# A change to a kernel

A Trainium2 kernel in raw Bass. Each change is traced through the code before it is run; then its result is given, and at the end why.

## The inputs

From the reference program:

~~~python
D_MODEL = 1024
BATCH = 1
SEQ = 512
DEPTH = 2
N_A_LAYERS = DEPTH // 2
N_B_LAYERS = DEPTH - N_A_LAYERS
SSM_GROUP = 16
SSM_GROUPS = D_MODEL // SSM_GROUP
SSM_STATE = 64
SSM_CHUNK = 128
DT_MIN = 1e-3
DT_MAX = 1e-1
HEAD_DIM = 64
N_HEADS = D_MODEL // HEAD_DIM
N_KV_HEADS = N_HEADS // 4
GQA_GROUP = N_HEADS // N_KV_HEADS
WINDOW = 128
ATTN_BLOCK = 128
ROPE_THETA = 500000.0
ROT_DIM = HEAD_DIM // 4
D_FF = 4 * D_MODEL
PLE_DIM = 256
RMS_EPS = 1e-6
NEG_INF = -1e30
RET_HEADS = 8
RET_DK = 64
RET_DV = 128
RET_CHUNK = 128
CONV_W = 1024
CONV_K = 3
MLA_HEADS = 8
MLA_NOPE = 128
MLA_ROPE = 64
MLA_DV = 128
Q_LORA = 384
KV_LORA = 256
ROPE_BASE = 10000.0
EPS = 1e-6
N_EVEN = (DEPTH + 1) // 2
N_ODD = DEPTH // 2
RET_QK = RET_HEADS * RET_DK
RET_V = RET_HEADS * RET_DV
EVEN_SPLITS = (RET_QK, RET_QK, RET_V, RET_V, CONV_W, CONV_W, CONV_W, CONV_W)
EVEN_IN = sum(EVEN_SPLITS)
EVEN_MIX = RET_V + CONV_W
MLA_QK = MLA_NOPE + MLA_ROPE
MLA_V = MLA_HEADS * MLA_DV
def setup_inputs(seed=0):
    out = dict(first_inputs(seed))
    for name, value in second_inputs(seed + 1).items():
        if name != "x":
            out[name + "_2"] = value
    return out
def setup_inputs(seed=0):
    import zlib
    import numpy as np
    out = dict(_drawn_inputs(seed))
    spreads = {}
    factors = {'norm_mix': 3.442,
     'ssm_lambda_re': 8.0,
     'kv_norm': 5.161,
     'attn_sinks': 3.323,
     'norm_ple': 8.0,
     'post_norm_2': 2.852,
     'even_conv_b_2': 8.0,
     'ret_gn_2': 5.016,
     'q_a_norm_2': 8.0,
     'kv_a_norm_2': 4.708}
    for name, (base, spread) in spreads.items():
        noise = np.random.default_rng([zlib.crc32(name.encode()), seed]).standard_normal(out[name].shape)
        drawn = base * np.exp(spread * noise) if base else spread * noise
        out[name] = __import__('jax').numpy.asarray(drawn.astype(out[name].dtype))
    for name, factor in factors.items():
        out[name] = (out[name] * factor).astype(out[name].dtype)
    return out
~~~

## The kernel

This version passes the check below. Parts that the changes do not touch are left out, as marked.

~~~python
from contextlib import ExitStack
import numpy as np
import concourse.bass as bass
from concourse import mybir
F32 = mybir.dt.float32
FR = mybir.dt.float32r
I32 = mybir.dt.int32
ALU = mybir.AluOpType
ACT = mybir.ActivationFunctionType
AX_X = mybir.AxisListType.X
P = 128
TOK = 512
D = 1024
KT = D // P
# ... lines 15 to 19 left out
GR, GH, NST = 64, 16, 64
ST = P // GH
NC = TOK // ST
SG = 8
NSL = GR // SG
QUARTERS = 4
GQ = GR // QUARTERS
W8 = SG * P
HD, NKV, GQA, WIN = 64, 4, 4, 128
NB = TOK // P
RH, RDK = 8, 64
MH, MN, MR = 8, 128, 64
QL, KL = 384, 256
RING = 4
# ... lines 34 to 46 left out
S0, SEG0, OUT0, NSTR, SEGS = {}, {}, {}, {}, {}
# ... lines 48 to 57 left out
                  ("gate1", 8), ("even", 8), ("conv", 8), ("ret", 8), ("odd", 8), ("lat", 5), ("oo", 8)]:
    XT[_name] = _x
    _x += _n
# ... lines 61 to 67 stand in the diff
GC = {}
_c = 0
for _name, _n in [("mix1", 8), ("kvn", 8), ("mlp0", 8), ("mlp1", 8), ("ple0", 8), ("ple1", 8), ("fin", 8), ("pre0", 8), ("pre1", 8),
                  ("post0", 8), ("post1", 8), ("gn", 8), ("qa", 3), ("kva", 2), ("cw", 24), ("cb", 8), ("sink", 16)]:
    GC[_name] = slice(_c, _c + _n)
# ... lines 73 to 75 left out
ROUND = 12582912.0
# ... lines 77 to 82 left out
        self.eng, self.sem, self.n, self.at = eng, sem, 0, None
    def now(self):
        return self.n if self.at is None else self.n + self.at[0] * self.at[1]
    def link(self, ins):
        ins.then_inc(self.sem, 1)
        self.n += 1
        self.eng.wait_ge(self.sem, self.now())
# ... lines 90 to 94 left out
def program(nc, a):
    with ExitStack() as top:
        def sem(name):
            return top.enter_context(nc.semaphore(name))
        def area(stack, name, shape, dt=F32):
            return stack.enter_context(nc.sbuf_tensor(name, shape, dt))
        ps = top.enter_context(nc.psum_tensor("ps", [P, 8, 512], F32))
        NRM, SX, SY, SZ = 4, 5, 6, 7
        QB = (SZ, NRM)
        raw = area(top, "raw", [P, RING, D])
        cst = area(top, "cst", [P, NCC])
        gp = area(top, "gp", [P, NGC])
        with ExitStack() as s5:
            Wc = area(s5, "Wc", [P, GR, NC])
            Wsn = area(s5, "Wsn", [P, GR, NC])
# ... lines 110 to 114 left out
            bt = area(s5, "bt", [P, W8])
# ... lines 116 to 122 left out
            S = area(s5, "S", [P, GR, NC])
# ... lines 124 to 126 left out
            ET = area(s5, "ET", [P, SG, P])
            d16 = area(s5, "d16", [GH, D])
            tab = area(s5, "tab", [P, 26, GR])
            bC = area(s5, "bC", [P, 2, GR * GH])
            pwr = area(s5, "pwr", [P, ST + 1, GR])
            pwi = area(s5, "pwi", [P, ST + 1, GR])
# ... lines 133 to 137 left out
            G2 = area(s5, "G2", [P, SG, P])
            E2 = area(s5, "E2", [P, SG, P])
# ... lines 140 to 148 left out
        ev = area(main, "ev", [P, 2, TOK])
# ... lines 150 to 153 left out
        rstd = area(main, "rstd", [P, TOK])
        cols = area(main, "cols", [P, 64])
        def pair(stack, name, tiles=KT):
            X[name] = (area(stack, name + "h", [P, tiles, TOK], FR), area(stack, name + "l", [P, tiles, TOK], FR))
        pair(main, "A")
        with ExitStack() as st:
# ... lines 160 to 179 left out
            with ExitStack() as st2:
                ybuf = area(st2, "ybuf", [P, KT, TOK])
# ... lines 182 to 203 left out
        ybuf3 = sg3
# ... lines 205 to 208 left out
        evac = sem("evac")
        x_hi = sem("x_hi")
        x_lo = sem("x_lo")
        to_act = sem("to_act")
# ... lines 213 to 219 left out
        last_sq, tok_rc, nrm_bc = sem("last_sq"), sem("tok_rc"), sem("nrm_bc")
# ... lines 221 to 227 left out
        silu_done = sem("silu_done")
        dve_ch, act_ch = sem("dve_ch"), sem("act_ch")
        in_cst, in_lam, in_bc, in_x, in_d = sem("in_cst"), sem("in_lam"), sem("in_bc"), sem("in_x"), sem("in_d")
        in_h, in_p, in_pos, in_k = sem("in_h"), sem("in_p"), sem("in_pos"), sem("in_k")
        in_a1, in_rt, in_cm = sem("in_a1"), sem("in_rt"), sem("in_cm")
# ... lines 233 to 239 stand in the diff
        k_out = sem("k_out")
        kst_ready, t_zero, g_ready, y_ps, yg_ready, yt_ps = (sem(n) for n in ("kst_ready", "t_zero", "g_ready", "y_ps", "yg_ready", "yt_ps"))
        toep = [sem("toep0"), sem("toep1")]
# ... lines 243 to 246 left out
        def C(name):
            return cst[:, CC[name]]
        def gain(name, m):
            return gp[:, GC[name].start + m:GC[name].start + m + 1]
# ... lines 251 to 256 stand in the diff
        LAT_K = {"qb": 3, "kvb": 2}
        p_raw = tab[:, M8 - 16:M8, :].rearrange("p (k a) c -> p k (a c)", k=2)
        squares = (sq, cy)
        def over(x, axis, n):
# ... lines 261 to 263 left out
            return x.to_broadcast(shape)
        def by_group(x):
            return x.rearrange("p (g h) -> p g h", h=GH)
        def matrices(eng, ch, out, tr, pw, pi, first, x, z, gs, op):
            def pws(p):
                return over(p[:, first:first + ST, gs].rearrange("p r g -> p g r"), 3, GH)
            def mat(x):
                return over(x[:, gs, :], 2, ST)
            def cols4(x):
                return x.rearrange("p (g r h) -> p g r h", r=ST, h=GH)
            eng.tensor_tensor(cols4(out), pws(pw), mat(x), ALU.mult)
            last = eng.tensor_tensor(cols4(tr), pws(pi), mat(z), ALU.mult)
            if op is None:
                return last
            ch.link(last)
            return eng.tensor_tensor(out, out, tr, op)
        def toeplitz(eng, half, lags):
            eng.wait_ge(kst_ready, half + 1)
            eng.wait_ge(t_zero, 1)
            for t in lags:
                eng.dma_start(T[GH * (ST - 1 - t):P, half, GH * t:GH * (t + 1), :], kst[0:GH * (t + 1), half, :, :]).then_inc(toep[half], 16)
# ... lines 285 to 293 stand in the diff
        def stats(un, k):
            return cols[:, 8 * (un % SLOTS1) + 2 * k:8 * (un % SLOTS1) + 2 * k + 2]
# ... lines 296 to 298 left out
        MX, NG, SUM, RC = range(4)
        finpre, eps2 = cols[:, 0:KT], cols[:, KT:KT + 1]
        tok_std, tok_rstd = cols[:, 48:48 + NB], cols[:, 48 + NB:48 + 2 * NB]
# ... lines 302 to 305 left out
        def _(sp):
            sp.dma_start(lam[:, :, :], a["lam"]).then_inc(in_lam, 16)
            sp.dma_start(cst[:, :], a["cst"]).then_inc(in_cst, 16)
# ... lines 309 to 313 left out
            sp.dma_start(bC[:, :, :], a["bc"][:, 2:4, :]).then_inc(in_bc, 16)
# ... lines 315 to 321 left out
            for sl in range(NSL):
# ... lines 323 to 326 left out
                if sl == NSL - 2:
                    sp.wait_ge(e_ready, NSL)
# ... lines 329 to 334 left out
            sp.wait_ge(s_ready, NSL)
# ... lines 336 to 340 left out
            sp.wait_ge(y_ps, NSL)
# ... lines 342 to 379 left out
                    next_strip(i, r)
            single_strips(E0, E1)
            with sp.Fori(E1, NS // RING) as i:
                for r in range(RING):
                    next_strip(i, r)
            for m in range(KT):
                sp.wait_ge(fin, m + 1)
                sp.dma_start(a["out"][m, :, :], h[:, m, :]).then_inc(out_sem, 16)
            sp.wait_ge(out_sem, 16 * KT)
        @block.gpsimd
        def _(pool):
            def clear(first, last):
                for lag in range(first, last):
                    done = nc.gpsimd.memset(T[:, lag // ST, GH * (lag % ST):GH * (lag % ST + 1), :], 0.0)
# ... lines 394 to 398 left out
            clear(9, 2 * ST).then_inc(t_zero, 1)
# ... lines 400 to 408 left out
                nc.gpsimd.tensor_tensor(X["P"][1][:, k, :], p_raw[:, k, :], X["P"][0][:, k, :].bitcast(F32), ALU.subtract).then_inc(x_lo, 1)
            pool.wait_ge(g_ready, NSL)
            for r in range(1, RING):
                low_strip(0, r)
            with pool.Fori(1, NS // RING) as i:
                for r in range(RING):
                    low_strip(i, r)
        @block.scalar
        def _(act):
            ch = Chain(act, act_ch)
            got = [0]
            nrm = [0]
            xs = [0]
            def split_strip(t, seg, slot=None, turn=None):
                if slot is None:
                    slot, turn = t % RING, t // RING + 1
                act.wait_ge(raw_in[slot], 16 * turn)
                if not isinstance(seg, int) or seg > 0:
                    act.wait_ge(seg_done, seg)
                nc.scalar.activation(whi[:, slot, :], raw[:, slot, :], ACT.Copy).then_inc(hi_ready, 1)
# ... lines 429 to 437 left out
            def asked():
                got[0] += 1
                act.wait_ge(to_act, got[0])
            def high(dst, m, src, scale=None):
                if scale is None:
                    nc.scalar.activation(X[dst][0][:, m, :], src, ACT.Copy).then_inc(x_hi, 1)
                else:
                    nc.scalar.activation(X[dst][0][:, m, :], src, ACT.Copy, scale=scale).then_inc(x_hi, 1)
                xs[0] += 1
            def root(n, bias=eps):
                nrm[0] += 1
                act.wait_ge(nrm_ps, nrm[0])
                nc.scalar.activation(std[:, :], ps[:, NRM, :], ACT.Sqrt, bias=bias, scale=1.0 / n).then_inc(nrm_std, 1)
# ... lines 451 to 457 left out
            nc.scalar.activation(tab[:, 8, :], tab[:, 7, :], ACT.Sin, bias=C("halfpi"), scale=-1.0).then_inc(tabs, 1)
            act.wait_ge(in_x, 16)
            nc.scalar.activation(S[:, :, :], u[:, :, :], ACT.Square).then_inc(sq_x, 1)
            act.wait_ge(sq_x, 1)
            act.wait_ge(in_d, 32)
            def gains(sl):
                for g in range(sl * SG, (sl + 1) * SG):
                    last = nc.scalar.activation(u[:, g, :], u[:, g, :], ACT.Copy, scale=gch[:, g:g + 1])
                last.then_inc(u_gain, 1)
            def rotations(q):
                gs = slice(q * GQ, (q + 1) * GQ)
                act.wait_ge(turns, q + 1)
# ... lines 470 to 514 stand in the diff
            def gelu(half):
                pair, b = half // 2, half % 2
                act.wait_ge(y_ps, half + 1)
                if pair >= 2:
                    act.wait_ge(yt_ps, pair - 1)
                nc.scalar.activation(yt[:, pair % 2, :, 4 * b:4 * b + 4, :], ps[:, half % 4, :].rearrange("p (g t h) -> p t g h", g=4, t=ST),
                                     ACT.Gelu_apprx_tanh).then_inc(yg_ready, 1)
            def feature_highs(pair):
                act.wait_ge(yt_ps, pair + 1)
                nc.scalar.activation(X["B"][0][:, 2 * pair:2 * pair + 2, :].rearrange("p m (c t) -> p m c t", t=ST), features, ACT.Copy).then_inc(x_hi, 2)
                xs[0] += 2
            act.wait_ge(s_ready, NSL)
# ... lines 527 to 555 left out
            def mlp(layer):
                root(D)
                for kind, c in (("up", 0), ("up", 1), ("down", 0), ("up", 2), ("down", 1), ("up", 3), ("down", 2), ("down", 3)):
                    name = f"{kind}{layer}_{c}"
                    if kind == "up":
                        dst = X[HIDDEN[layer][c % 2]][0]
                        with act.Fori(0, 8 // RING) as i:
                            for j in range(RING):
# ... lines 564 to 566 left out
                                nc.scalar.activation(dst[:, RING * i + j, :], ev[:, 0, :], ACT.Square).then_inc(x_hi, 1)
# ... lines 568 to 617 left out
            def exp1(pair):
                asked()
                for un in (2 * pair, 2 * pair + 1):
                    for n in range(2):
                        last = nc.scalar.activation(sm1[:, un % SLOTS1, n, :], sm1[:, un % SLOTS1, n, :], ACT.Exp, bias=stats(un, NG)[:, n:n + 1],
                                                    scale=float(HD) ** -0.5, accum_out=stats(un, SUM)[:, n:n + 1])
# ... lines 624 to 667 left out
            def value(n, dst, m, bank=SZ):
                act.wait_ge(vt_ps, n + 1)
                nc.scalar.copy(dst[:, :, m * P:(m + 1) * P], ps[:, bank, :].rearrange("p (n d) -> p n d", n=NB)).then_inc(vt_done, 1)
# ... lines 671 to 675 left out
            for m in range(8):
                ahead("even", 16 + m)
                act.wait_ge(evac, E0 + 16 + m + 1)
                nc.scalar.activation(sgr[:, m, :], ev[:, m % 2, :], ACT.Silu).then_inc(silu_done, 1)
            def head_squares(hh):
                act.wait_ge(r_ps, hh + 1)
                nc.scalar.activation(sq[:, :], ps[:, (SZ, SY)[hh % 2], :], ACT.Square).then_inc(ssq_ready, 1)
# ... lines 683 to 702 left out
            act.wait_ge(seg_done, SEG0["eout"])
# ... lines 704 to 706 left out
            def post(name, ends):
                for m in range(KT):
                    for l in ((2 * m, 2 * m + 1) if name == "eout" else (m,)):
                        ahead(name, l)
                    if m < KT - 1:
                        act.wait_ge(evac, OUT0[name] + m + 1)
                        answer(nc.scalar.activation(sq[:, :], (ybuf if name == "eout" else ybuf3)[:, m, :], ACT.Square))
                nrm[0] += 1
                act.wait_ge(seg_done, SEG0[name] + ends * KT)
                act.wait_ge(ssq_ready, nrm[0] - (name == "oout"))
                nc.scalar.activation(sq[:, :], ps[:, (OUT0[name] + KT - 1) % RING, :], ACT.Square).then_inc(last_sq, 1)
                act.wait_ge(nrm_ps, nrm[0])
                nc.scalar.activation(tok_std, ps[:, SZ, 0:NB], ACT.Sqrt, bias=eps, scale=1.0 / D).then_inc(nrm_std, 1)
# ... lines 720 to 744 left out
            def exp3(un):
                n, q0 = (un % NB + 1) * P, 8 * (un % SLOTS)
                asked()
                answer(nc.scalar.activation(sm3[:, un % SLOTS, 0:n], sm3[:, un % SLOTS, 0:n], ACT.Exp, bias=cols[:, q0 + 1:q0 + 2],
                                            scale=MSCALE, accum_out=cols[:, q0 + 2:q0 + 3]))
# ... lines 750 to 754 left out
            for un in range(U3):
# ... lines 756 to 759 left out
                nc.scalar.copy(ev[:, un % 2, 0:n], ps[:, 2 + un % 2, 0:n]).then_inc(pt_ready, 1)
# ... lines 761 to 765 left out
                if un % NB == 2:
                    ahead("mgate", un // NB)
            gates(MH - 1)
            act.wait_ge(o_out, MH)
            high("C", MH - 1, sg[:, :])
            post("oout", 1)
            assert xs[0] == XT["oo"] + 8
        @block.tensor
        def _(pe):
            nrm = [0]
            def product(slot, k, bank, xh, xl, first, last):
                w = slice(k * P, (k + 1) * P)
                out = ps[:, bank, :]
# ... lines 779 to 781 left out
            def short_strip(name, l, per, k_tiles, x, xt, x0=0, banks=None):
                slot = (S0[name] + l) % RING
                pe.wait_ge(lo_ready, S0[name] + l + 1)
                for q in range(per):
                    o = OUT0[name] + per * l + q
                    bank = o % RING if banks is None else banks[q]
# ... lines 788 to 795 left out
            def transpose_inputs(sl):
                pe.wait_ge(e_ready, sl + 1)
                for half in range(2):
                    if sl:
                        pe.wait_ge(et_sb, 2 * sl - 1 + half)
                    for g in range(4):
                        last = nc.tensor.transpose(ps[:, 2 + half, g * P:(g + 1) * P], E[:, sl % 2, 4 * half + g, :], C("ident"))
                    last.then_inc(et_ps, 1)
# ... lines 804 to 809 left out
            for sl in range(NSL):
                pe.wait_ge(et_sb, 2 * sl + 2)
# ... lines 812 to 816 left out
                last.then_inc(v_ps, 1)
# ... lines 818 to 820 left out
                for g in range(SG):
                    gg = sl * SG + g
# ... lines 823 to 825 left out
            def outputs_of(pair):
                pe.wait_ge(g_ready, 2 * pair + 2)
                pe.wait_ge(s_ready, 2 * pair + 2)
                pe.wait_ge(toep[pair // 2], 16 * ST)
                if pair == 0:
                    pe.wait_ge(k_out, 2)
                for g in range(SG):
                    half = 2 * pair + g // 4
                    if g % 4 == 0 and half >= 4:
                        pe.wait_ge(yg_ready, half - 3)
                    outs = [ps[64 * b:64 * b + 64, half % 4, g % 4 * P:(g % 4 + 1) * P] for b in range(2)]
# ... lines 837 to 846 stand in the diff
                pe.wait_ge(yg_ready, 2 * pair + 2)
                if pair:
                    pe.wait_ge(x_lo, XT["y"] + 2 * pair)
                for t in range(ST):
                    last = nc.tensor.transpose(ps[:, SY + t // 4, t % 4 * P:(t % 4 + 1) * P], yt[:, pair % 2, t, :, :].rearrange("p g h -> p (g h)"), C("ident"))
# ... lines 852 to 862 left out
            def strip(name, l, j, x, xt, step=1, each=None):
                slot, bank = (S0[name] + j) % RING, (OUT0[name] + j) % RING
# ... lines 865 to 907 left out
            def norm(src=None, bank=NRM):
                nrm[0] += 1
                pe.wait_ge(ssq_ready, nrm[0])
                nc.tensor.matmul(ps[:, bank, :], C("ones"), acc[:, :] if src is None else src, start=True, stop=True).then_inc(nrm_ps, 1)
# ... lines 912 to 918 left out
            def token_norm(i):
# ... lines 920 to 923 left out
                nrm[0] += 1
                pe.wait_ge(ssq_ready, nrm[0])
                token_sums(acc, True, False)
                pe.wait_ge(last_sq, i + 1)
                token_sums(sq, False, True).then_inc(nrm_ps, 1)
                pe.wait_ge(tok_rc, i + 1)
                for j in range(NB):
                    last = nc.tensor.matmul(ps[:, SY, j * P:(j + 1) * P], tok_rstd[:, j:j + 1].to_broadcast([P, P]), C("ident"), start=True, stop=True)
                last.then_inc(nrm_bc, 1)
            def partners(src, bank, perm="perm2"):
                nc.tensor.matmul(ps[:, bank, :], C(perm), src, start=True, stop=True).then_inc(rope_ps, 1)
            def transposes(src, bank, n=NB):
                for k in range(n):
                    last = nc.tensor.transpose(ps[:, bank, k * P:(k + 1) * P], src[:, k * P:(k + 1) * P], C("ident"))
# ... lines 938 to 941 left out
            first_strips("kv", 3, "A", XT["kvq"])
# ... lines 943 to 986 left out
            def out_part(l, k):
                bank = QB[l] if l < 2 else (OUT0["wo"] + l) % RING
# ... lines 989 to 1005 left out
            for pair in range(PAIRS):
                m, half = 2 + (pair + 1) // 2, (pair + 1) % 2
# ... lines 1008 to 1023 left out
                        last = nc.tensor.transpose(ps[:, 2 + un % 2, k * P:(k + 1) * P], sm1[:, un % SLOTS1, k // 2, k % 2 * P:(k % 2 + 1) * P], C("ident"))
# ... lines 1025 to 1109 left out
            with pe.Fori(0, 2) as i:
                for j in range(8):
                    slot, bank = (S0["eout"] + j) % RING, (OUT0["eout"] + j // 2) % RING
# ... lines 1113 to 1178 left out
            strips("oout", "C", XT["oo"])
            token_norm(1)
        @block.vector
        def _(dve):
            ch = Chain(dve, dve_ch)
            V = nc.vector
            asks, given, nrm, norms = [0], [0], [0], [0]
# ... lines 1186 to 1188 left out
            dt, lr, th, y, r, mag, sn, cs, ar, ai, den, inv, nr, cr, ci, t1, t2, m8, tn = (
# ... lines 1190 to 1241 left out
            ch.link(V.tensor_scalar(sEi[:, :, :], pEi[:, :, :], C("nsgn"), None, ALU.mult))
# ... lines 1243 to 1245 left out
            def quarter(q):
                return slice(q * GQ, (q + 1) * GQ)
            def raw_angles(q):
# ... lines 1249 to 1254 stand in the diff
            def gc(x):
                return x.rearrange("p (g c) -> p g c", g=SG)
            def scan(sl):
                gs = slice(sl * SG, (sl + 1) * SG)
                dve.wait_ge(v_sb, sl + 1)
                dve.wait_ge(w_ready, QUARTERS * sl // NSL + 1)
                V.tensor_tensor(gc(z1[:, :]), Wc[:, gs, :], gc(vsb[:, :]), ALU.mult)
                dve.wait_ge(vp, 32 * (sl + 1))
                ch.link(V.tensor_tensor(gc(z2[:, :]), Wsn[:, gs, :], gc(vsw), ALU.mult))
                ch.link(V.tensor_tensor(z1[:, :], z1[:, :], z2[:, :], ALU.add))
                dve.wait_ge(d_ready, sl + 1)
                V.tensor_tensor_scan(z2[:, :], dec[:, :, :].rearrange("p g c -> p (g c)"), z1[:, :], 0.0, ALU.mult, ALU.add).then_inc(z_ready, 1)
            def turn_back(sl):
                gs = slice(sl * SG, (sl + 1) * SG)
# ... lines 1269 to 1272 left out
                V.tensor_tensor(S[:, gs, 1:NC], gc(z1[:, :])[:, :, 0:NC - 1], gc(z3[:, :])[:, :, 0:NC - 1], ALU.subtract).then_inc(s_ready, 1)
                dve.wait_ge(s_ready, sl + 1)
            def inputs(sl):
                gs = slice(sl * SG, (sl + 1) * SG)
                if sl:
                    dve.wait_ge(e_ready, sl)
                if sl >= 2:
                    dve.wait_ge(et_ps, 2 * sl - 2)
                    dve.wait_ge(e_used, sl - 1)
                matrices(V, ch, E[:, sl % 2, :, :].rearrange("p g n -> p (g n)"), bt[:, :], pEr, sEi, 0, b1, b2, gs, ALU.add).then_inc(e_ready, 1)
            def outputs(sl):
                if sl:
                    dve.wait_ge(g_ready, sl)
                if sl in (2, 3):
                    dve.wait_ge(e_used, NSL + sl - 3)
                elif sl >= 4:
                    dve.wait_ge(y_ps, 2 * (sl // 2 - 1))
# ... lines 1290 to 1297 stand in the diff
                V.tensor_tensor(u[:, gs, :], u[:, gs, :], over(ssum[:, 2, :], 1, SG), ALU.mult).then_inc(u_ready, 1)
            inputs(0)
            dve.wait_ge(ss_ps, 1)
            V.tensor_reduce(ssum[:, 0, :], ps[:, NRM, :].rearrange("p (g c) -> p c g", c=NC), AX_X, ALU.add).then_inc(ss_x, 1)
            ch.link(raw_angles(0))
# ... lines 1303 to 1309 stand in the diff
            V.memset(S[:, :, 0:1], 0.0)
            inputs(1)
# ... lines 1312 to 1314 left out
            scaled_inputs(1)
            def kernel_diagonal(b):
# ... lines 1317 to 1332 stand in the diff
                        ch.link(V.tensor_scalar(pwi[:, 1:, :], pwi[:, 1:, :], -1.0, None, ALU.mult))
                    outputs(sl + 2 - NSL)
                turn_back(sl)
                if sl == NSL - 1:
                    kernel_diagonal(1)
            def ask(ins):
                ins.then_inc(to_act, 1)
                asks[0] += 1
# ... lines 1341 to 1343 left out
            def out_ready(name, o, ends=1):
                dve.wait_ge(seg_done, SEG0[name] + ends * (o + 1))
            def bank(name, o):
                return ps[:, (OUT0[name] + o) % RING, :]
            def low(dst, m, src, g=None):
                xs[0] += 1
                dve.wait_ge(x_hi, xs[0])
                hi, lo = X[dst][0][:, m, :].bitcast(F32), X[dst][1][:, m, :]
                if g is None:
                    V.tensor_tensor(lo, src, hi, ALU.subtract).then_inc(x_lo, 1)
                else:
                    V.scalar_tensor_tensor(lo, src, g, hi, ALU.mult, ALU.subtract).then_inc(x_lo, 1)
# ... lines 1356 to 1359 left out
            def add_square(last):
                dve.wait_ge(acc_add, adds[0])
                V.tensor_tensor(acc[:, :], acc[:, :], sq[:, :], ALU.add).then_inc(ssq_ready if last else acc_add, 1)
# ... lines 1363 to 1367 left out
            def scaled(name, o, dst, ends=1, at=None, by=None):
                out_ready(name, o, ends)
                V.tensor_tensor(dst, bank(name, o) if at is None else ps[:, at, :], (rstd if by is None else by)[:, :], ALU.mult).then_inc(evac, 1)
            def rotate(n, src, dst, cos, sin, s1, s2):
# ... lines 1372 to 1374 left out
                V.tensor_tensor(dst, s1, s2, ALU.add).then_inc(rope_done, 1)
            def rotate_by(n, src, dst, part_bank, cos, sin, s1, s2):
# ... lines 1377 to 1379 left out
                V.tensor_tensor(dst, s1, s2, ALU.add).then_inc(rope_done, 1)
# ... lines 1381 to 1391 left out
            dve.wait_ge(g_ready, NSL)
            feature_lows(1)
            feature_lows(2)
            for m in range(4):
                out_ready("proj0", m)
                V.tensor_copy(ple[:, m, :], ps[:, (0, 1, NRM, SX)[m], :]).then_inc(evac, 1)
            feature_lows(3)
            for m in range(4, KT):
                out_ready("proj0", m)
                V.tensor_copy(ple[:, m, :], bank("proj0", m)).then_inc(evac, 1)
            dve.wait_ge(in_pos, 16)
            ch.link(V.tensor_copy(rsin[:, :], rcos[:, :].bitcast(I32)))
            ch.link(V.tensor_scalar(rsin[:, :], rsin[:, :], C("inv"), None, ALU.mult))
# ... lines 1405 to 1408 left out
            for m in range(KT + 1):
# ... lines 1410 to 1415 left out
                if m < KT:
                    answered()
                    out_ready("glu", 2 * m + 1)
                    V.tensor_tensor(ev[:, 0, :], bank("glu", 2 * m + 1), sg[:, :], ALU.mult).then_inc(evac, 2)
                if m < KT:
                    dve.wait_ge(evac, OUT0["glu"] + 2 * m + 2)
                    ask(V.tensor_tensor(h[:, m, :], h[:, m, :], ev[:, 0, :], ALU.add))
                    dve.wait_ge(to_act, asks[0])
# ... lines 1424 to 1457 left out
                    ch.link(V.tensor_tensor(finpre, gp[:, GC["fin"]], gp[:, GC["pre0"]], ALU.mult))
# ... lines 1459 to 1560 left out
            V.scalar_tensor_tensor(acc2, acc[:, :], EPS, acc2, ALU.mult, ALU.add).then_inc(ssq_ready, 2)
# ... lines 1562 to 1583 left out
                last = V.scalar_tensor_tensor(h[:, m, :], h[:, m, :], gain("fin", m), sgr[:, KT - 1, :], ALU.mult, ALU.mult)
# ... lines 1585 to 1596 left out
            def masked_scores(jp, b):
# ... lines 1598 to 1600 left out
                V.tensor_tensor(by_chunk(ev[:, 1, :]), by_chunk(ps[:, (SZ, SY)[b], :]), over(rmask[:, hh, :], 1, NB), ALU.mult).then_inc(rs_sb, 1)
# ... lines 1602 to 1611 left out
            def states(jp):
                dve.wait_ge(rkv_ps, jp + 1)
                ch.link(V.tensor_copy(acc[:, P:2 * P], ps[:, SX, 0:P]))
                gam = cst[:, CC["gam"].start + jp:CC["gam"].start + jp + 1]
# ... lines 1616 to 1621 left out
            def head_out(jp, b):
# ... lines 1623 to 1627 left out
                V.scalar_tensor_tensor(sgr[:, hh, :], std[:, :], gain("gn", hh), sgr[:, hh, :], ALU.mult, ALU.mult).then_inc(r_out, 1)
            for k in range(8):
# ... lines 1630 to 1638 left out
                dve.wait_ge(to_act, asks[0])
# ... lines 1640 to 1648 left out
                scaled("even", o + 3, ev[:, 0, :])
                answered()
                ask(V.tensor_tensor(cy[:, :], cy[:, :], sg[:, :], ALU.mult))
                dve.wait_ge(to_act, asks[0])
                low("A", k, cy[:, :])
                if k % 2 == 0:
                    masked_scores(jp, 1)
            dve.wait_ge(r_out, RH)
            for hh in range(RH):
                low("C", hh, sgr[:, hh, :])
            def post(name, buf, g, ends):
                start_sum()
                norms[0] += 1
                for m in range(KT):
                    if m < KT - 1:
                        out_ready(name, m, ends)
                    else:
                        dve.wait_ge(last_sq, norms[0])
                    V.tensor_copy(buf[:, m, :], bank(name, m)).then_inc(evac, 1)
                    if m < KT - 1:
                        answered()
                        add_square(m == KT - 2)
                nrm[0] += 1
                dve.wait_ge(nrm_std, nrm[0])
                V.reciprocal(tok_rstd, tok_std).then_inc(tok_rc, 1)
                dve.wait_ge(nrm_bc, norms[0])
                dve.wait_ge(evac, OUT0[name] + KT)
                for m in range(KT + 1):
                    if m < KT:
                        if m >= 2 and name == "eout":
                            dve.wait_ge(to_act, asks[0] - 1)
                        elif m >= 2:
                            dve.wait_ge(fin, m - 1)
                        ch.link(V.scalar_tensor_tensor(ev[:, m % 2, :], buf[:, m, :], gain(g, m), ps[:, SY, :], ALU.mult, ALU.mult))
                        last = V.tensor_tensor(h[:, m, :], h[:, m, :], ev[:, m % 2, :], ALU.add)
                        if name == "eout":
                            ask(last)
                        else:
                            last.then_inc(fin, 1)
                    if m and name == "eout":
                        dve.wait_ge(to_act, asks[0] - (m < KT))
                        low("A", m - 1, h[:, m - 1, :], gain("pre1", m - 1))
            post("eout", ybuf, "post0", 2)
            root()
            scaled("odd", 0, kr)
            start_sum()
            for m in range(5):
                scaled("odd", 1 + m, kn[:, m, :])
                if m == 4:
# ... lines 1698 to 1711 left out
            V.tensor_tensor(acc[:, :], sq[:, :], ev[:, 0, :], ALU.add).then_inc(ssq_ready, 1)
# ... lines 1713 to 1731 left out
            def masked_max3(un):
                n, q0 = (un % NB + 1) * P, 8 * (un % SLOTS)
                dve.wait_ge(sc_ps, PAIRS + un + 1)
                V.tensor_tensor(sm3[:, un % SLOTS, 0:n], ps[:, un % 2, 0:n], cm[:, TOK - n:TOK], ALU.add).then_inc(sc_out, 1)
# ... lines 1736 to 1743 left out
            def gated(hh):
                dve.wait_ge(o_ps, KT + hh + 1)
                dve.wait_ge(silu_done, 8 + hh + 1)
                V.tensor_tensor(sg[:, :], ps[:, SX + hh % 2, :], sg3[:, hh, :], ALU.mult).then_inc(o_out, 1)
            masked_max3(0)
            masked_max3(1)
            for un in range(U3):
# ... lines 1751 to 1757 left out
                if un % NB == 2 and un > NB:
                    low("C", un // NB - 1, sg[:, :])
                if un % NB == NB - 1:
                    scaled("mgate", un // NB, sg3[:, un // NB, :], at=NRM)
            gated(MH - 1)
            dve.wait_ge(o_out, MH)
            low("C", MH - 1, sg[:, :])
            post("oout", ybuf3, "post1", 1)
            assert xs[0] == XT["oo"] + 8
        return nc
def constants():
    f = np.float32
    cst = np.zeros((P, NCC), f)
    cst[:, CC["ident"]] = np.eye(P)
    cst[:, CC["ones"]] = 1.0
# ... lines 1773 to 1777 left out
    cst[:, CC["perm1"]], cst[:, CC["perm2"]] = m1, m2
    cst[:, CC["half"]] = np.where(np.arange(P) % 64 < 32, -1.0, 1.0)[:, None]
    cst[:, CC["eps"]] = EPS
    cst[:, CC["halfpi"]] = np.pi / 2
# ... lines 1782 to 1788 stand in the diff
    lg = np.log1p(-np.exp2(-5.0 - np.arange(RH)))
    k = np.arange(P)
    cst[:, CC["zeta"]] = np.exp(lg[None, :] * (P - 1.0 - k[:, None])) * RDK ** -0.5
    for j in range(4):
        cst[:, CC["gam"].start + j] = np.exp(lg[2 * j + (k >= 64)] * P)
# ... lines 1794 to 1881 left out
~~~

## The check

Each version is built for the chip and then run in the instruction-level simulator with its race detector on. The run must end, and the outputs must be finite and agree with the reference within bounds. A version can fail by a data race, a semaphore race, a deadlock, NaN or inf, wrong values, a read of memory that it has not written, or a refusal by the build. The simulator fills memory that was never written with NaN and refuses most reads of bytes that still belong to an earlier tile.

## Change 1, to the kernel above

~~~diff
--- before.py
+++ after.py
@@ -61,7 +61,7 @@
 CC = {}
 _c = 0
 for _name, _n in [("ident", P), ("perm1", P), ("perm2", P), ("ones", P), ("half", 1),
-                  ("eps", 1), ("halfpi", 1), ("sgn", 1), ("nsgn", 1), ("turn", 1), ("round", 1), ("inv", 1), ("gam", 4), ("zeta", RH), ("chunk", NC)]:
+                  ("eps", 1), ("halfpi", 1), ("sgn", 1), ("nsgn", 1), ("turn", 1), ("inv", 1), ("gam", 4), ("zeta", RH), ("chunk", NC)]:
     CC[_name] = slice(_c, _c + _n)
     _c += _n
 NCC = _c
@@ -233,7 +233,6 @@
         fin, out_sem = sem("fin"), sem("out_sem")
         tabs, ang, sq_x, ss_x, ss_ps, std_x, u_ready = (sem(n) for n in ("tabs", "ang", "sq_x", "ss_x", "ss_ps", "std_x", "u_ready"))
         c_ready = sem("c_ready")
-        ang_made, ang_round = sem("ang_made"), sem("ang_round")
         u_gain, turns, w_ready = sem("u_gain"), sem("turns"), sem("w_ready")
         e_ready, e_used, et_ps, et_sb, v_ps, v_sb, vp, d_ready, z_ready, zp, s_ready = (
             sem(n) for n in ("e_ready", "e_used", "et_ps", "et_sb", "v_ps", "v_sb", "vp", "d_ready", "z_ready", "zp", "s_ready"))
@@ -251,6 +250,7 @@
         eps = C("eps")
         M8 = 20
         U1 = 8 * 2 * 2
+        SUMS = 2
         PAIRS = U1 // 2
         U3 = MH * NB
         MSCALE = float(MN + MR) ** -0.5
@@ -285,9 +285,7 @@
         def out_place(sl):
             return (G if sl // 2 % 2 == 0 else E)[:, sl % 2, :, :]
         def second_place(sl):
-            if sl // 2 % 2 == 0:
-                return (G2 if sl % 2 == 0 else ET)[:, :, :]
-            return E2[:, :, :] if sl % 2 else bt[:, :].rearrange("p (g n) -> p g n", g=SG)
+            return (G2[:, :, :], ET[:, :, :], E2[:, :, :], bt[:, :].rearrange("p (g n) -> p g n", g=SG))[sl]
         features = ps[:, SY:SZ + 1, :].rearrange("p b (t s c) -> p s c (b t)", t=ST // 2, s=2)
         def by_token(x):
             return x.rearrange("p (c t) -> p c t", t=ST)
@@ -470,45 +468,42 @@
                 nc.scalar.activation(Wsn[:, gs, :], Wc[:, gs, :], ACT.Sin, scale=C("turn"))
                 ch.link(nc.scalar.activation(Wc[:, gs, :], Wc[:, gs, :], ACT.Abs))
                 nc.scalar.activation(Wc[:, gs, :], Wc[:, gs, :], ACT.Sin, bias=C("halfpi"), scale=-2 * PI_IN).then_inc(w_ready, 1)
+            def transposed(sl):
+                for half in range(2):
+                    act.wait_ge(et_ps, 2 * sl + half + 1)
+                    nc.scalar.copy(ET[:, 4 * half:4 * half + 4, :], ps[:, 2 + half, :].rearrange("p (g n) -> p g n", g=4)).then_inc(et_sb, 1)
             def kernel_part(b):
                 act.wait_ge(e_used, NSL // 2 * (b + 1))
                 nc.scalar.copy(kst[:, b, :, :].rearrange("p h g -> p g h"), by_group(ps[:, b, :])).then_inc(k_out, 1)
+            TOEP = {NSL // 2 + 1: range(3), NSL // 2 + 2: range(3, 6), NSL - 1: range(6, ST)}
             gains(0)
             gains(1)
             act.wait_ge(ss_x, 1)
             nc.scalar.activation(ssum[:, 1, :], ssum[:, 0, :], ACT.Sqrt, bias=eps, scale=1.0 / D).then_inc(std_x, 1)
             gains(2)
+            transposed(0)
+            rotations(0)
             for sl in range(NSL):
-                if sl:
-                    act.wait_ge(v_ps, sl)
-                for half in range(2):
-                    act.wait_ge(et_ps, 2 * sl + half + 1)
-                    nc.scalar.copy(ET[:, 4 * half:4 * half + 4, :], ps[:, 2 + half, :].rearrange("p (g n) -> p g n", g=4)).then_inc(et_sb, 1)
-                if sl == NSL // 2:
-                    kernel_part(0)
-                if sl == 0:
-                    rotations(0)
                 act.wait_ge(v_ps, sl + 1)
                 if sl:
                     act.wait_ge(z_ready, sl)
                 nc.scalar.copy(vsb[:, :], ps[:, SX, :]).then_inc(v_sb, 1)
                 nc.scalar.copy(dec[:, :, 1:NC], over(tab[:, M8, sl * SG:(sl + 1) * SG], 2, NC - 1)).then_inc(d_ready, 1)
-                if sl % 2 == 0 and sl + 2 < NSL:
-                    gs = slice((sl // 2 + 1) * GQ, (sl // 2 + 2) * GQ)
-                    act.wait_ge(ang_made, sl // 2 + 1)
-                    nc.scalar.activation(Wsn[:, gs, :], Wc[:, gs, :], ACT.Identity, bias=C("round")).then_inc(ang_round, 1)
-                if sl == NSL - 1:
-                    kernel_part(1)
+                if sl + 1 < NSL:
+                    transposed(sl + 1)
                 if sl % 2 == 1 and sl + 1 < NSL:
                     rotations(sl // 2 + 1)
                 if sl + 3 < NSL:
                     gains(sl + 3)
-                if sl in (NSL // 2 + 1, NSL // 2 + 2):
-                    toeplitz(act, 0, range(4) if sl == NSL // 2 + 1 else range(4, ST))
+                if sl == NSL // 2 - 1:
+                    kernel_part(0)
+                if sl in TOEP:
+                    toeplitz(act, 0, TOEP[sl])
                 if sl == NSL - 1:
                     act.wait_ge(in_p, 16)
                     for k in range(2):
                         high("P", k, p_raw[:, k, :])
+                    kernel_part(1)
                 if sl == NSL - 2:
                     act.wait_ge(s_ready, 2)
                     split_strip(0, 0)
@@ -837,10 +832,11 @@
                     for b in range(2):
                         gg = (2 * pair + b) * SG + g
                         nc.tensor.matmul(outs[b], u[:, gg, :], T[:, gg // (GR // 2), :, gg % (GR // 2)], start=True, stop=False)
-                    for place in (out_place, second_place):
+                    places = (out_place, second_place) if pair < SUMS else (out_place,)
+                    for place in places:
                         for b in range(2):
                             gg = (2 * pair + b) * SG + g
-                            last = nc.tensor.matmul(outs[b], S[:, gg, :], place(2 * pair + b)[:, g, :], start=False, stop=place is second_place)
+                            last = nc.tensor.matmul(outs[b], S[:, gg, :], place(2 * pair + b)[:, g, :], start=False, stop=place is places[-1])
                     if g % 4 == 3:
                         last.then_inc(y_ps, 1)
             def features_of(pair):
@@ -1249,6 +1245,7 @@
                 return V.tensor_tensor(Wc[:, quarter(q), :], over(tn[:, quarter(q)], 2, NC), over(C("chunk"), 1, GQ), ALU.mult)
             def wrap_angles(q):
                 gs = quarter(q)
+                ch.link(V.tensor_scalar(Wsn[:, gs, :], Wc[:, gs, :], ROUND, None, ALU.add))
                 V.scalar_tensor_tensor(Wc[:, gs, :], Wsn[:, gs, :], ROUND, Wc[:, gs, :], ALU.subtract, ALU.subtract).then_inc(turns, 1)
             dve.wait_ge(in_bc, 32)
             b1, b2 = by_group(bB[:, 0, :]), by_group(bB[:, 1, :])
@@ -1290,8 +1287,9 @@
                 if sl == 1:
                     dve.wait_ge(v_ps, NSL)
                 gs = slice(sl * SG, (sl + 1) * SG)
-                matrices(V, ch, out_place(sl).rearrange("p g n -> p (g n)"), second_place(sl).rearrange("p g n -> p (g n)"), pwr, pwi, 1,
-                         by_group(bC[:, 0, :]), by_group(bC[:, 1, :]), gs, None).then_inc(g_ready, 1)
+                second = second_place(sl).rearrange("p g n -> p (g n)") if sl < 2 * SUMS else bt[:, :]
+                matrices(V, ch, out_place(sl).rearrange("p g n -> p (g n)"), second, pwr, pwi, 1,
+                         by_group(bC[:, 0, :]), by_group(bC[:, 1, :]), gs, None if sl < 2 * SUMS else ALU.add).then_inc(g_ready, 1)
             def scaled_inputs(sl):
                 gs = slice(sl * SG, (sl + 1) * SG)
                 dve.wait_ge(u_gain, sl + 1)
@@ -1303,7 +1301,6 @@
             dve.wait_ge(std_x, 1)
             ch.link(V.reciprocal(ssum[:, 2, :], ssum[:, 1, :]))
             scaled_inputs(0)
-            ch.link(V.tensor_scalar(Wsn[:, quarter(0), :], Wc[:, quarter(0), :], ROUND, None, ALU.add))
             wrap_angles(0)
             V.tensor_scalar(bC[:, 0, :], bC[:, 0, :], C("sgn"), None, ALU.mult).then_inc(c_ready, 1)
             V.memset(dec[:, :, 0:1], 0.0)
@@ -1317,16 +1314,14 @@
                 dve.wait_ge(k_out, b + 1)
                 V.tensor_tensor(kst[0:GH, b, :, :], kst[0:GH, b, :, :], skip[:, b, :, :], ALU.add).then_inc(kst_ready, 1)
             for sl in range(NSL):
+                scan(sl)
                 if sl == NSL // 2:
                     kernel_diagonal(0)
-                scan(sl)
                 if sl + 2 < NSL:
                     if sl % 2 == 0:
-                        raw_angles(sl // 2 + 1).then_inc(ang_made, 1)
+                        ch.link(raw_angles(sl // 2 + 1))
+                        wrap_angles(sl // 2 + 1)
                     inputs(sl + 2)
-                    if sl % 2 == 0:
-                        dve.wait_ge(ang_round, sl // 2 + 1)
-                        wrap_angles(sl // 2 + 1)
                     scaled_inputs(sl + 2)
                 else:
                     if sl == NSL - 2:
@@ -1782,7 +1777,6 @@
     cst[:, CC["sgn"]] = np.where(np.arange(P) < 64, 1.0, -1.0)[:, None]
     cst[:, CC["nsgn"]] = -cst[:, CC["sgn"]]
     cst[:, CC["turn"]] = 2 * PI_IN * cst[:, CC["sgn"]]
-    cst[:, CC["round"]] = ROUND
     cst[:, CC["chunk"]] = np.arange(NC)[None, :]
     inv = (f(10000.0) ** (-np.arange(0, MR, 2, dtype=f) / f(MR))).astype(f)
     cst[:, CC["inv"]] = inv[np.arange(P) % 32][:, None]
~~~

### Trace

1. The hunks in order.
 - `CC` loses the one-column entry `round`.
 - Semaphores `ang_made` and `ang_round` go.
 - `SUMS = 2` is new.
 - `second_place` becomes a four-entry tuple G2, ET, E2, bt, indexed by `sl`.
 - ACT loop: `transposed(sl)` is factored out and moved one slice ahead. `kernel_part(0)` moves to the end of trip 3, and `kernel_part(1)` to after the `high("P", ...)` calls. The lag ranges of `toeplitz` become a dict, and the Identity rounding goes.
 - PE `outputs_of`: pairs 2 and 3 use `out_place` only.
 - DVE `wrap_angles` does its own ROUND add into Wsn.
 - DVE `outputs`: slices 4 to 7 pass `bt` as scratch with ALU.add.
 - DVE start: the separate ROUND add goes. In the loop, `scan` precedes `kernel_diagonal(0)`, and angles are wrapped at once.
 - `constants()` drops the `round` column.

2. Constants: TOK 512, ST 8, NC 64, SG 8, NSL 8, QUARTERS 4, GQ 16, W8 1024. NCC drops by one. The offsets in `CC` are computed and the host fills by name, so the columns after `turn` move together. The printed uses of `C("round")` and of both semaphores are all removed. Closed.

3. Does the angle chain still order its writes? `ch.link(raw_angles(q))` waits for Wc. The ROUND add into Wsn is linked as well, and the last subtract then increments `turns`. The Trainium skill (VectorE page) says that a Vector instruction following its producer with no semaphore can read stale data; both dependencies here have a wait. For q = 0, `ch.link(raw_angles(0))` stands earlier. ACT `rotations(q)` waits `turns` for q+1 before it overwrites Wsn. The scan of slice sl reads quarter sl//2, and the wrap at sl = 0 touches quarter 1, which is disjoint. The operands are legal SBUF fp32. Closed.

4. Does the ACT reordering keep ET safe? `transposed(0)` runs before the loop. In trip sl, `v_ps` for sl+1 is waited first, so PE has consumed ET of slice sl before `transposed(sl+1)` overwrites it. PE's `et_sb` waits need 2*sl+2: after `transposed(0)` the count is 2, and after `transposed(7)` it is 16. Trip 7 skips the call. The counts hold.

5. Can the new order deadlock?
 - `transposed(sl+1)` needs `et_ps` 2*sl+4, hence `e_ready` sl+2. DVE issues `inputs(0)` and `inputs(1)` before its loop and `inputs(sl+2)` in trip sl. At ACT trip 0 slice 1 is ready. At trip 3, slice 4 comes from DVE trip 2, whose scan needs `v_sb` 3, given in ACT trip 2.
 - `rotations(1)` in ACT trip 1 needs `turns` 2, from DVE trip 0. `scan(2)` needs `w_ready` 4*2//8+1 = 2, given there.
 - `kernel_part(0)` in ACT trip 3 needs `e_used` 4, PE work on slices 0 to 3. DVE `kernel_diagonal(0)` now follows `scan(4)`, and `k_out` 1 precedes ACT trip 4. No cycle shows.

6. Do the `toeplitz` lags still total? Trips 5, 6 and 7 take range(3), range(3,6) and range(6,8): eight DMAs of 16, which is the 16*ST that PE awaits. `kst_ready` 1 comes from DVE trip 4. `kernel_part(1)` waits `e_used` 8 and gives `k_out` 2 before `kernel_diagonal(1)`. Closed.

7. Are the PE flags right for pairs 2 and 3? `places` is `(out_place,)`, so `stop=place is places[-1]` is true on the S matmul, and T's matmul has start=True. For pairs 0 and 1 the last place is `second_place`. `second_place(sl)` is called only for sl 0 to 3, so the tuple index stays in range. The sign is a question as well: before, both products were accumulated in PSUM; with ALU.add they are added on DVE, which gives the same sum. Arithmetic closes.

8. Who owns each second buffer? Slice 0 has G2, slice 1 ET, slice 2 E2 and slice 3 bt. ET for slice 1 is guarded by `dve.wait_ge(v_ps, NSL)`. bt was DVE scratch in `inputs`; `inputs(7)` in DVE trip 5 is its last such use, on the same engine and earlier, with each result linked or awaited through `e_ready`. `outputs(3)` therefore fills a free bt.

9. Is bt free again when `outputs(4)` takes it as scratch? The reader is PE pair 1: `outs[b] ... second_place(2 * pair + b)[:, g, :]`, with 2+1 = 3, so it reads bt for g = 0 to 7. It starts only after `pe.wait_ge(g_ready, 2 * pair + 2)`, that is `g_ready` 4, which `outputs(3)` gives. Its completion is `y_ps` 3 (g = 3) and 4 (g = 7), since each pair adds two.

10. The waits of `outputs(4)`: `dve.wait_ge(g_ready, sl)` gives 4, its own engine's previous result. The branch `elif sl >= 4: dve.wait_ge(y_ps, 2 * (sl // 2 - 1))` gives 2*(2-1) = 2. The `sl == 1` wait does not apply. The function's lines are all printed, ending with the diff hunk. So `y_ps` 2 proves only that pair 0 is done, which frees G for `out_place(4)` and used to free G2, the old second place of slice 4.

11. `matrices` with op ADD then runs `tr = bt`: `eng.tensor_tensor(cols4(tr), pws(pi), mat(z), ALU.mult)`. It follows `g_ready` 4 by one Vector multiply of 1024 elements. PE pair 1 has 8 groups of 6 matmuls to run after that same `g_ready` 4, half of them from its second four groups. Nothing in these lines orders DVE's write of bt after PE's reads.

12. Could a later wait cover it? `outputs(5)` also waits `y_ps` 2, and `outputs(6)` waits `y_ps` 4, which comes after two writes of bt. The lines that call `outputs(2)` to `outputs(7)` are left out, so an ordering there cannot be excluded. The printed `feature_lows(1)` stands only after `g_ready` NSL, so pair 1's own features do not come earlier.

13. Do slices 5 to 7 reusing bt conflict on DVE itself? Each waits `g_ready` sl, the add's completion, so the scratch is free of its previous reader. Only PE's read of slice 3 is exposed.

14. Weighing: the angle, ET, toeplitz and kernel-part changes close. The uncovered access is DVE's scratch write to bt in `outputs(4)` against PE pair 1's reads of slice 3's second product. The old rotation of buffers matched the `y_ps` waits; the new use of bt needs `y_ps` 4 and has 2. The race detector should report it first; wrong values would be the consequence if it did not. The forecast is a data race, with the hidden call lines as the main doubt.

Verdict before the run: it fails with a data race (chance of passing: 10 in 100).

### Result

The version failed with a data race.

~~~text
RaceCondition: Single-core race (core 0)
WRITE(bt) without proper synchronization with prior op READ(bt) which is PE instruction #254, but this WRITE is only synchronized with PE instructions through #248.
Prior Instruction I-3319 :  PE Matmult out=[dt.float32@ps_set+263168:[[4096, 64], [1, 128]]] in=[dt.float32@bt_set:[[1024, 128], [1, 128]], dt.float32@S_set+1536:[[4096, 128], [1, 64]]] start_tensor_calc=False stop_tensor_calc=True tile_size=(128, 64) tile_position=(0, 64) 
Current Instruction I-11006 : DVE TensorTensor out=[dt.float32@bt_set:[[1024, 128], [1, 1024]]] in=[dt.float32@pwi_set+96:[[576, 128], [1, 8], [64, 8], [0, 16]], dt.float32@bC_set+1536:[[2048, 128], [16, 8], [0, 8], [1, 16]]] op=AluOpType.mult  update:S[dve_ch]++1
~~~

## Trying a fix

Steps 10 and 11 found it: PE Matmult I-3319 (#254) reads bt with S+1536, group 24, slice 3; DVE's TensorTensor I-11006 overwrites bt, synchronized only through #248. If bt stays the scratch, the repair can supply y_ps 4; waiting keeps bt as scratch without extending another buffer's life.

~~~diff
--- before.py
+++ after.py
@@ -1284,5 +1284,5 @@
                     dve.wait_ge(e_used, NSL + sl - 3)
                 elif sl >= 4:
-                    dve.wait_ge(y_ps, 2 * (sl // 2 - 1))
+                    dve.wait_ge(y_ps, 2 * SUMS)
                 if sl == 1:
                     dve.wait_ge(v_ps, NSL)
~~~

Each pair gives two y_ps, so y_ps 4 follows PE's last read of bt; slices 6 and 7 already waited for 4. Pair 1 needs g_ready 4 and s_ready 4, given before outputs(4), and toep[0]. A deadlock would need a left-out PE line before pair 1 that waits for later DVE work, which is unlikely. A later fault hidden by this race is the main doubt. Chance of passing: 87 in 100.

The patched version passed the check.

The run confirms that `y_ps` 4 removes the race and that no deadlock or later fault stood behind it; the patched version was not run on a chip. The patch cures the fault and keeps the change, but gives up the overlap of both multiplies of `outputs(4)` with PE pair 1. Another place to mend is the scratch: G2, whose printed PE reads end with pair 0, would need only `y_ps` 2.

## Why change 1 failed

The rule comes from the message: a write must be ordered after every earlier read of the same bytes by another engine. The Trainium skill (the overview of the architecture) adds that engines run independently and unsynced access to the same memory is a real hazard.

Before the change `outputs(4)` wrote its second product into G2, and `bt`, the second place of slice 2, was written again only in `outputs(6)`, after `y_ps` 4.

With the change, a chip could overwrite `bt` before pair 1's later groups read it (not run).

The trace in hindsight. Steps 9 to 11 decided it, and they hold. Recounted: the eight lags, 3 + 3 + 2, give 16*ST; `scan(2)` needs `w_ready` 2; before the patch `outputs(5)` also waited for 2 and `outputs(6)` for 4. Step 12 rested on left-out lines, the calls of `outputs(2)` onward; the message settles that doubt, since it finds the write synchronized only through #248. Steps 5 and 6 relied on `e_used` increments that are not printed; the patched version keeps that reordering and passed.

To carry over. When a buffer becomes scratch for a later stage, find its last reader under every name and compare the semaphore count that reader reaches with the count the writer waits for: the old wait may cover only the buffer used before.
